# A change to a kernel

A Trainium2 kernel in raw Bass. Each change is traced through the code before it is run; then its result is given, and at the end why.

## The inputs

From the reference program:

~~~python
D_MODEL = 1024
BATCH = 1
SEQ = 128
DEPTH = 2
DEC_BATCH = 1
DEC_SEQ = 256
PAST_LEN = 128
GRID_W = 64
N_MIXERS = 2
N_HY = (DEPTH + 1) // 2
N_RG = DEPTH // 2
HY_ORDER = 2
HY_SHORT = 3
FILTER_BANDS = 16
FILTER_EMB = 1 + 2 * FILTER_BANDS
FILTER_HIDDEN = 64
FILTER_EPS = 1e-6
MIN_DECAY = math.log(1e-2) / 0.3
MAX_DECAY = math.log(1e-2) / 1.5
D_RNN = D_MODEL
RG_BLOCK = 256
RG_NBLOCKS = D_RNN // RG_BLOCK
RG_CONV = 4
RG_C = 8.0
N_EXPERTS = 16
N_GROUPS = 4
EXPERTS_PER_GROUP = N_EXPERTS // N_GROUPS
TOP_K = 2
D_EXPERT = 1024
MOE_BLOCK = 128
NORM_EPS = 1e-6
kernel_name = 'hybrid_hyena_rglru_moe_diffusion_step'
~~~

The reference program's inputs, by name, type and shape:

~~~text
x_prompt: float32 [1, 128, 1024]
x_sample: float32 [1, 256, 1024]
state_rglru: float32 [1, 1, 2, 1024]
c: float32 [1, 1024]
c_ctx: float32 [1024]
ada_w: float32 [2, 1024, 6144]
ada_b: float32 [2, 6144]
norm_mix: float32 [2, 1024]
norm_moe: float32 [2, 1024]
norm_final: float32 [1024]
hy_w_in: float32 [1, 1024, 3072]
hy_b_in: float32 [1, 3072]
hy_conv_w: float32 [1, 3, 3072]
hy_conv_b: float32 [1, 3072]
hy_f_w1: float32 [1, 33, 64]
hy_f_b1: float32 [1, 64]
hy_f_freq: float32 [1, 64]
hy_f_w2: float32 [1, 64, 64]
hy_f_b2: float32 [1, 64]
hy_f_w3: float32 [1, 64, 4096]
hy_f_skip: float32 [1, 2, 1024]
hy_w_out: float32 [1, 1024, 1024]
hy_b_out: float32 [1, 1024]
rg_w_in: float32 [1, 1024, 2048]
rg_b_in: float32 [1, 2048]
rg_conv_w: float32 [1, 4, 1024]
rg_conv_b: float32 [1, 1024]
rg_wa: float32 [1, 2, 4, 256, 256]
rg_ba: float32 [1, 2, 1024]
rg_wx: float32 [1, 2, 4, 256, 256]
rg_bx: float32 [1, 2, 1024]
rg_lambda: float32 [1, 2, 1024]
rg_w_out: float32 [1, 1024, 1024]
rg_b_out: float32 [1, 1024]
router_w: float32 [1024, 16]
router_bias: float32 [16]
moe_w1: float32 [2, 16, 1024, 1024]
moe_w3: float32 [2, 16, 1024, 1024]
moe_w2: float32 [2, 16, 1024, 1024]
~~~

## The kernel

This version passes the check below. Parts that the changes do not touch are left out, as marked.

~~~python
from contextlib import ExitStack
import collections
import math
import numpy as np
import concourse.bass as bass
from concourse import mybir
F32 = mybir.dt.float32
I32 = mybir.dt.int32
ALU = mybir.AluOpType
ACT = mybir.ActivationFunctionType
AX = mybir.AxisListType.X
P = 128
D = 1024
KD = D // P
CTX, LAT, GRID = 128, 256, 64
N = CTX + LAT
NT = N // P
TILES = ((0,), (1, 2))
HALF = 512
LAYERS, NE, NG = 2, 16, 4
SLOTS = 10
UNROLL = 2
WORDS = 4096
# ... lines 24 to 26 left out
BASE = 64
EXTRA = 32
NX = (N - BASE) // EXTRA
# ... lines 30 to 39 left out
BA, BX, ST, NMIX, NMOE = 0, 16, 32, 48, 64
# ... lines 41 to 51 left out
def constants():
# ... lines 53 to 65 left out
    for name, n in (("lat", LAT), ("ctx", CTX)):
        k = np.arange(n) if n == CTX else np.concatenate([np.arange(0, n, 2), np.arange(n - 1, 0, -2)])
        sign = (-1.0) ** k
        at = np.pi * (2 * k[None, :] + 1) * (2 * np.arange(n)[:, None] + 1) / (4 * n)
        plus, minus = np.cos(at) + sign * np.sin(at), np.cos(at) - sign * np.sin(at)
        half = n // 2
        both = np.stack([plus[:half], minus[:half]])
# ... lines 73 to 76 left out
        at = np.pi * (2 * k[None, :] + 1) * filter_times(n)[:, None] / (2 * n)
# ... lines 78 to 94 left out
    def __init__(self, engine, sem, base=0):
        self.engine, self.sem, self.base, self.n = engine, sem, base, 0
# ... lines 97 to 99 left out
        self.engine.wait_ge(self.sem, self.base + self.n)
PER = dict(sq=8, ss_mm=1, rms=1, rinv=1, rb_mm=1, nrm=8, hT_act=BY_ACT, hT_dve=KD - BY_ACT, ada_mm=12, o_mm=8, x_upd=8,
           rt_mm=3, rt_ev=1, rt_exp=1, rt_max=1, rt_mask=1, tok_mm=6, tok=6, route=1, pick=18, gpick=16,
           xT_mm=16, xT=16, w1_mm=16, w13_mm=16, sig=16, hid=16, gpT_mm=8, gpT=8, hidT_mm=16, hidT=16, w2_mm=16, yo=16,
# ... lines 104 to 119 stand in the diff
ADA = LAYERS * 24
X_AT, A_AT, FIRST_AT = (0, 1), (2, 3, 14), (2, 3, 14, 7, 8, 9, 0, 1)
K_AT, W_AT = 4 * PIECE, 10 * PIECE
ACC_AT = 15 * PIECE
# ... lines 124 to 133 left out
def plan():
    used, where = collections.Counter(), {}
    def take(key, slot, n=1):
        where[key] = (slot, used[slot] + 1)
        used[slot] += n
    for kind, n in stream():
        at = FIRST_AT[n] if kind == "ada" and n < 8 else A_AT[(n - 8) % 3] if kind == "ada" else \
# ... lines 141 to 150 left out
        for slot in range(SLOTS):
# ... lines 152 to 170 left out
    for u, (engine, key) in enumerate(order):
# ... lines 172 to 175 left out
def program(nc, A, y_prompt, y_sample, new_state):
    where, (pool, pool_order, pool_count) = plan(), pool_plan()
    with ExitStack() as ctx:
# ... lines 179 to 181 left out
        def S(name):
            if name not in sems:
                sems[name] = ctx.enter_context(nc.semaphore(name))
            return sems[name]
        halves = sb("halves", [P, SLOTS * WORDS])
        ring = halves[:, 0:SLOTS * WORDS].rearrange("p (s w) -> p s w", s=SLOTS)
# ... lines 188 to 192 left out
        RG = sb("RG", [P, HALF])[:, :]
# ... lines 194 to 200 left out
        VT = sb("VT", [P, 4, P])
# ... lines 202 to 204 left out
        small = sb("small", [P, 100])
        PS = ctx.enter_context(nc.psum_tensor("PS", [P, 8, HALF], F32))
        passes = small[0:1, 96:97]
# ... lines 208 to 249 left out
        counts_i = misc[0:1, 860:860 + 2 * NE].bitcast(I32)
        def cut(region, at, n):
            return region[:, at:at + n]
        pick = stack[:, 0, :].rearrange("p (t r) -> p t r", t=NT)
        gpick = cut(hT, 192, NT * P).rearrange("p (t r) -> p t r", t=NT)
        xT = cut(hT, 576, 2 * HALF).rearrange("p (i c m) -> p i c m", i=2, m=P)
        gpT = cut(hT, 1600, N)
        hid = cut(hT, 1984, HALF)
        hidT = cut(hT, 2496, HALF).rearrange("p (c m) -> p c m", m=P)
        yo = (cut(misc, 0, HALF), RG)
# ... lines 260 to 263 left out
        Xpick = cut(misc, 1088, NT * EXTRA).rearrange("p (t r) -> p t r", t=NT)
        Xgpick = cut(misc, 1184, NT * P).rearrange("p (t r) -> p t r", t=NT)
        Xxg = cut(misc, 1568, 256)
        XxT = cut(misc, 1824, 256).rearrange("p (c m) -> p c m", m=P)
        XgpT = cut(misc, 2080, N)
        Xhid = cut(misc, 2464, 256)
        XhidT = cut(pre[:, :, :].rearrange("p a n -> p (a n)"), 0, 256).rearrange("p (c m) -> p c m", m=P)
        Xyo = cut(misc, 2720, 256)
# ... lines 272 to 281 left out
        def _(sp):
            def load(key, src, dst, *released):
                for sem, value in released:
                    sp.wait_ge(S(sem), value)
                sp.dma_start(dst, src).then_inc(S(f"w_ready{where[key][0]}"), 16)
            def k8(slot):
                return ring[:, slot, :].rearrange("p (k n) -> p k n", k=8)
            def k4(slot):
                return ring[:, slot, :].rearrange("p (k n) -> p k n", k=4)
            sp.dma_start(hT[0:64, 640:1216], A["filter_in"]).then_inc(S("f_in"), 16)
            ada = [A["ada_w"][l].rearrange("(k p) n -> p k n", p=P) for l in range(LAYERS)]
            w_in = [A[name][0].rearrange("(k p) n -> p k n", p=P) for name in ("hy_w_in", "rg_w_in")]
            w_out = [A[name][0].rearrange("(k p) n -> p k n", p=P) for name in ("hy_w_out", "rg_w_out")]
            def columns(src, q):
                return src[:, :, q * HALF:(q + 1) * HALF]
# ... lines 297 to 299 left out
            sp.dma_start(xc[:, :, :], A["x"]).then_inc(S("x_in"), 16)
            def k_piece(key, k):
                at = int(where[key][0][5:]) * PIECE
                return halves[:, at:at + PIECE].rearrange("p (k n) -> p k n", k=k)
            for kind, n in stream():
                key = (kind, n)
                if kind == "ada":
                    if n >= 8:
                        sp.wait_ge(S("ada_mm"), n - 7 if n < 11 else n - 2)
                    k, g = n % 8, n % 24 // 8
                    sp.dma_start(k_piece(key, 1), ada[n // 24][:, k:k + 1, PIECE * g:PIECE * g + PIECE]) \
                        .then_inc(S(where[key][0]), 16)
                elif kind == "in":
                    if n < 2:
                        sp.wait_ge(S("ada_mm"), 7 + n)
                    else:
                        sp.wait_ge(S("in_mm0"), 2 * n - 2)
                    sp.dma_start(k_piece(key, 8), w_in[0][:, :, 256 * n:256 * n + 256]).then_inc(S(where[key][0]), 16)
                else:
                    if n < 3:
                        sp.wait_ge(S("ada_mm"), ADA)
# ... lines 321 to 334 stand in the diff
                def expert(c, e):
                    name, half = order[c]
                    n = w[name].shape[2] // 2
                    return w[name][:, l * NE:(l + 1) * NE][:, bass.ds(e, 1), n * half:n * half + n, :]
                def load_expert(c, r, e, *released):
# ... lines 340 to 349 stand in the diff
                        load_expert(c, r, e, ("w1_mm", before("w1_mm", l) + e - 1), ("x_w1_mm", X_BEGUN + passes))
# ... lines 351 to 358 stand in the diff
                    load_expert(3, 0, 0, ("pl_mm", pool["y", 2, 3][0] + 1))
                    load_expert(4, 0, 0, ("pl_mm", pool["y", 3, 3][0] + 1))
                    load_expert(5, 0, 0, ("z_done", UNITS))
                    load_expert(0, 1, 1, ("Y", NT * UNITS))
                    load_expert(0, 0, 0, ("o_mm", 8))
                    load_expert(1, 0, 0, ("o_mm", 8))
# ... lines 365 to 371 stand in the diff
                    load_expert(0, 0, 0, ("rg_done", 6))
                    load_expert(2, 0, 0, ("in_mm1", 12))
                    load_expert(3, 0, 0, ("in_mm1", 16))
                    load_expert(0, 1, 1, ("rg_done", 8))
                    load_expert(4, 0, 0, ("o_mm", 16))
                    load_expert(5, 0, 0, ("o_mm", 16))
# ... lines 378 to 392 stand in the diff
            a = nc.scalar
            act.dma_start(VT[:, :, :], A["vectors"]).then_inc(S("v_in"), 16)
            act.dma_start(cst[:, 0:NEARLY], A["cst"][:, 0:NEARLY]).then_inc(S("ones_in"), 16)
            act.dma_start(window, A["window"]).then_inc(S("win_in"), 16)
# ... lines 397 to 401 left out
            a.activation(pre[:, 0, 0:16], cond, ACT.Sigmoid).then_inc(S("c_sig"), 1)
            def emptied(key, dst):
                u = pool[key][0]
                act.wait_ge(S("pl_mm"), u + 1)
                a.activation(dst, PS[:, 3 + u % 5, 0:dst.shape[1]], ACT.Copy).then_inc(S("pl_act"), 1)
# ... lines 407 to 425 left out
            a.activation(stack[64:P, 1, :], stack[64:P, 0, :], ACT.Copy, scale=-1.0).then_inc(S("f_stack"), 1)
# ... lines 427 to 439 left out
            def table(function):
                a.activation(small[:, 99:100], eps, function).then_inc(S("table"), 1)
            def norm(tag, sem, value):
                if tag:
                    table(ACT.Sqrt)
# ... lines 445 to 450 stand in the diff
                        e = group * UNROLL + r
                        extra = act.value_load(counts_i[0:1, bass.ds(e, 1)], min_val=0, max_val=NX)
# ... lines 453 to 484 stand in the diff
                        emptied(("K", i, ft, r), spec[i][r][:, ft, :])
            def filter_abs(i):
                act.wait_ge(S("pl_dve"), pool["rows", i, NT - 1, 1][2])
                if i:
# ... lines 489 to 491 left out
            def ada_rows(g):
# ... lines 493 to 495 left out
                a.activation(RG, PS[:, 2, :], ACT.Copy).then_inc(S("rows_ev"), 1)
# ... lines 497 to 618 left out
            for l in range(LAYERS):
# ... lines 620 to 625 left out
                def token_tile(i):
                    act.wait_ge(S("tok_mm"), before("tok_mm", l) + i + 1)
                    a.activation(h[:, i // 2, i % 2 * HALF:i % 2 * HALF + HALF].rearrange("p (k c) -> p k c", k=4),
                                 PS[:, 2 + i, :].rearrange("p (c k) -> p k c", k=4), ACT.Copy).then_inc(S("tok"), 1)
                table(ACT.Exp)
                act.wait_ge(S("rt_mm"), before("rt_mm", l) + 1)
                a.activation(pre[:, 0, :], PS[:, 0, 0:N], ACT.Copy).then_inc(S("rt_ev"), 1)
# ... lines 633 to 645 left out
            for i in range(6):
                act.wait_ge(S("y_mm"), i + 1)
                half, t = Y_ORDER[i]
# ... lines 649 to 661 left out
        def _(pe):
            def mm(out, lhsT, rhs, start, stop):
                return nc.tensor.matmul(out, lhsT, rhs, start=start, stop=stop)
            def tr(out, in_):
                n = in_.shape[0]
                return nc.tensor.transpose(out, in_, ident[0:n, 0:n])
            def ready(key, more=0):
                slot, use = where[key]
                pe.wait_ge(S(f"w_ready{slot}"), 16 * use + more)
            def piece(key):
                sem, use = where[key]
                pe.wait_ge(S(sem), 16 * use)
                at = int(sem[5:]) * PIECE
# ... lines 675 to 703 left out
            def spectrum(i):
                lat = lags[:, 2 * CTX:].rearrange("p (k r f) -> p k r f", k=2, r=2)
                pe.wait_ge(S("pl_dve"), pool["rows", i, NT - 1, 1][2])
                for r, src in enumerate((fa, fb)):
                    bank = take(("K", i, 0, r))
                    mm(PS[:, bank, :], lags[:, CTX * r:CTX * r + CTX], src[:, 0, :], True, True).then_inc(S("pl_mm"), 1)
                for r, src in enumerate((fa, fb)):
                    for k in (1, 0):
                        bank = take(("K", i, 1 + k, r))
                        mm(PS[:, bank, :], lat[:, k, r, :], src[:, 1 + k, :], True, True).then_inc(S("pl_mm"), 1)
# ... lines 714 to 755 left out
            mm(PS[0:64, 1, 0:N], f_w1, features, True, True).then_inc(S("f_mm"), 1)
# ... lines 757 to 797 left out
            def mixer0():
                pe.wait_ge(S("f_sin"), 1)
                mm(PS[:, 1, 0:N], f_w2, f_h1, True, True).then_inc(S("f_mm"), 1)
# ... lines 801 to 850 left out
            def mixer1():
# ... lines 852 to 902 left out
                tr(PS[0:16, 0, 0:P], state_cols).then_inc(S("st_mm"), 1)
# ... lines 904 to 908 left out
            def token_tile(l, i):
                t, half = i // 2, i % 2
# ... lines 911 to 936 left out
            def chunk(rows, c):
                return rows[:, 2 * P * (c // 2):2 * P * (c // 2) + 2 * P].rearrange("p (c j) -> p j c", j=2)[:, c % 2, :]
            def gather(l, bank, groups, picked, width):
                m = P // groups
                for t in range(NT):
                    for g in range(groups):
                        last = mm(PS[m * g:m * g + m, bank, 0:width], picked[:, t, :],
                                  h[:, t, width * g:width * g + width], t == 0, t == NT - 1)
                return last
            def tokens_of_two(i):
                for c in range(4):
                    at = HALF * i + P * c
                    for t in range(NT):
                        last = mm(PS[:, TOKEN_BANKS[i], P * c:P * c + P], h[:, t, at:at + P], pick[:, t, :],
                                  t == 0, t == NT - 1)
                last.then_inc(S("xT_mm"), 1)
            def weight(r, c):
                return ring[:, moe_slot(r, c), :].rearrange("p (k n) -> p k n", k=4)
            def expert_layer(l):
                def arrived(c, r, group):
                    slot = moe_slot(r, c)
                    use = where["moe", l, slot][1]
                    if c < 4:
# ... lines 960 to 1002 stand in the diff
                    tokens_of_two(i)
                pe.wait_ge(S("route"), before("route", l) + 1)
                m = BASE
                def combine(k, bank):
                    g, c = k // 4, k % 4
                    mm(PS[:, bank, 0:N], yo[g][:, P * c:P * c + P], gpT, True, True).then_inc(S("c_mm"), 1)
                def passed(passes_done, bank):
                    at = [b for k, b in X_COMBINE].index(bank)
                    pe.wait_ge(S("x_acc"), X_ADDED - 8 + 8 * passes_done + at + 1)
                def spread(l, pair, passes_done, lo, hi):
                    for i in range(lo, hi):
                        bank = SPREAD_BANKS[i]
                        if i == 0:
                            pe.wait_ge(S("acc_done"), added(l, pair))
                        if bank in SPREAD_BANKS[:i]:
                            pe.wait_ge(S("acc_done"), added(l, pair, SPREAD_BANKS.index(bank) + 1))
                        else:
                            passed(passes_done, bank)
                        combine(COMBINE[i][0], bank)
                with pe.Fori(0, NE // UNROLL) as group:
                    for r in range(UNROLL):
                        e = group * UNROLL + r
# ... lines 1025 to 1030 stand in the diff
                                if k % 4 == 0:
                                    if b == 2 and r == 0:
                                        pe.wait_ge(S("xT"), before("xT", l) + 2 * group + half + 1)
                                    arrived(c, r, group)
                                for g in range(2):
                                    last = mm(PS[m * g:m * g + m, b, :], xT[:, half, k % 4, m * r:m * r + m],
# ... lines 1037 to 1090 stand in the diff
                    combine(k, bank)
            for l in range(LAYERS):
                if l == 0:
                    mixer0()
# ... lines 1095 to 1100 left out
            for i, (half, t) in enumerate(Y_ORDER):
                pe.wait_ge(S("acc_done"), added(LAYERS, 0) + 4 + 4 * half)
                bank = 2 + 2 * t + half
                for c in range(4):
                    last = tr(PS[:, bank, P * c:P * c + P], xc[:, 4 * half + c, P * t:P * t + P])
                last.then_inc(S("y_mm"), 1)
        @block.vector
        def _(dve):
# ... lines 1109 to 1117 left out
                            pre[:, 0, 0:16].rearrange("p (s k) -> p k s", s=2), ALU.mult).then_inc(S("c_ready"), 1)
            link(v.memset(passes, 0.0))
            v.memset(small[0:1, 93:94], 0.0).then_inc(S("acc_done"), ADDED)
            v.memset(small[0:1, 94:95], 0.0).then_inc(S("c_mm"), SPREAD)
# ... lines 1122 to 1127 stand in the diff
                dve.wait_ge(S("pl_mm"), u + 1)
                return 3 + u % 5
            def mod_columns(n):
                l, g = n // 3, n % 3
# ... lines 1132 to 1138 left out
            def norm_scale(tag):
                l = tag // 2
                sc_, at = ((SC1, NMIX), (SC2, NMOE))[tag % 2]
                weight = VT[:, 2, at + 8 * l:at + 8 * l + 8].unsqueeze(2).broadcast_to([P, KD, 2])
                v.scalar_tensor_tensor(MODA[:, tag, :, :], MOD[:, l, 8 * sc_:8 * sc_ + 8, :], 1.0, weight,
# ... lines 1144 to 1167 left out
            def norm_apply(tag):
                if tag % 2 == 0 and tag:
                    dve.wait_ge(S("acc_done"), ADDED + before("acc_done", tag // 2))
                dve.wait_ge(S("rb_mm"), tag + 1)
                for k in range(KD):
                    v.tensor_tensor(hT3[:, k, :], xc[:, k, :], PS[:, 1, 0:N], ALU.mult).then_inc(S("nrm"), 1)
# ... lines 1174 to 1375 left out
            def recurrence(j):
# ... lines 1377 to 1387 left out
                for c in range(2):
                    col = ST + 8 * d + 2 * n + c
                    for s, lo, hi in ((0, 0, CTX), (1, CTX, N)):
                        at = (lambda ap: ap[:, lo:hi]) if d == 0 else (lambda ap: ap[:, lo:hi][:, ::-1])
# ... lines 1392 to 1413 left out
            def mixer1():
# ... lines 1415 to 1435 left out
                v.memset(small[0:1, 94:95], 0.0).then_inc(S("rec_out"), 1)
# ... lines 1437 to 1516 left out
            def count_extras(l):
# ... lines 1518 to 1529 left out
                if l == 0:
                    v.memset(small[0:1, 97:98], 0.0).then_inc(S("x_acc"), X_ADDED)
                v.memset(small[0:1, 95:96], 0.0).then_inc(S("route"), 1)
                dve.wait_ge(S("route"), before("route", l) + 1)
            def expert_layer(l):
# ... lines 1535 to 1553 left out
                def add_output(l, pair, tiles, passes_done=None):
                    dve.wait_ge(S("acc_done"), added(l, pair))
                    if passes_done is not None:
                        dve.wait_ge(S("x_acc"), X_ADDED + 8 * passes_done)
                    for i, (k, bank) in enumerate(tiles):
                        dve.wait_ge(S("c_mm"), before("c_mm", l) + 8 * pair + i + 1)
                        add_expert(l, k, bank).then_inc(S("acc_done"), 1)
# ... lines 1561 to 1567 stand in the diff
                    dve.wait_ge(S("x_sig"), n + 1)
                    xch.link(v.tensor_tensor(Xhid, Xhid, PS[:, 4, 0:256], ALU.mult))
                    dve.wait_ge(S("x_w13_mm"), X_BEGUN + n + 1)
                    v.tensor_tensor(Xhid, Xhid, PS[:, 5, 0:256], ALU.mult).then_inc(S("x_hid"), 1)
                    dve.wait_ge(S("x_pick"), n + e + (NE * l + 1))
# ... lines 1573 to 1586 stand in the diff
                for r, column in enumerate((cols[:, 0:3], pcols)):
                    one_hot(pick[:, :, BASE * r:BASE * r + BASE], base_iota, column, None, BASE, "pick")
                count_extras(l)
                with dve.Fori(0, NE // UNROLL) as group:
                    for r in range(UNROLL):
                        e = group * UNROLL + r
                        ch = Chain(dve, S("moe_chain"), DVE_BASE_LINKS * (e + NE * l))
                        extra = dve.value_load(counts_i[0:1, bass.ds(e, 1)], min_val=0, max_val=NX)
                        done = dve.value_load(counts_i[0:1, NE:][0:1, bass.ds(e, 1)], min_val=0, max_val=2 * LAYERS * NX)
# ... lines 1596 to 1602 left out
                        dve.wait_ge(S("xT_mm"), before("xT_mm", l) + 2 * group + 2)
                        one_hot(pick[:, :, BASE * r:BASE * r + BASE], base_iota, pcols, None, BASE, "pick")
                        dve.wait_ge(S("sig"), before("sig", l) + e + 1)
                        ch.link(v.tensor_tensor(hid, hid, PS[:, 2, :], ALU.mult))
                        one_hot(gpick[:, :, BASE * r:BASE * r + BASE], base_iota, cols[:, 0:3], cols[:, 3:6], BASE,
# ... lines 1608 to 1628 stand in the diff
                else:
                    norm(2 * l)
                    mixer1()
                residual(l)
# ... lines 1633 to 1643 left out
                v.scalar_tensor_tensor(h[:, t, :], PS[:, 2 + 2 * t:4 + 2 * t, :].rearrange("p b n -> p (b n)"),
                                       rstd[:, t:t + 1], nf, ALU.mult, ALU.mult).then_inc(S("y_out"), 1)
Z_ORDER = ((0, 0), (0, 1), (1, 0), (2, 0), (1, 1), (2, 1))
COMBINE = ((0, 2), (4, 3), (1, 4), (5, 5), (2, 7), (6, 0), (3, 6), (7, 1))
# ... lines 1648 to 1654 stand in the diff
def laid_out(inputs, features):
    vectors = np.zeros((4, P, P), np.float32)
    def put(block, at, a):
        rows = np.asarray(a, np.float32).reshape(-1, P)
        vectors[block, at:at + rows.shape[0]] = rows
    for block, at, name in ((0, HB, "hy_b_in"), (0, HW, "hy_conv_w"), (0, HCB, "hy_conv_b"), (1, SKIP, "hy_f_skip"),
# ... lines 1661 to 1664 left out
        put(block, at, inputs[name])
# ... lines 1666 to 1674 left out
    filter_in[:, N + 64:N + 192] = np.tile(np.asarray(inputs["hy_f_w2"])[0], (1, 2))
    return np.ascontiguousarray(vectors.transpose(2, 0, 1)), \
        np.ascontiguousarray(x.T.reshape(KD, P, N).transpose(1, 0, 2)), router, filter_in
def kernel(**inputs):
# ... lines 1679 to 1684 left out
    A = {name: nc.dram_tensor(f"in_{name}", a.shape, F32, kind="ExternalInput").ap() for name, a in arrays.items()}
# ... lines 1686 to 1689 left out
~~~

## The check

Each version is built for the chip and then run in the instruction-level simulator with its race detector on. The run must end, and the outputs must be finite and agree with the reference within bounds. A version can fail by a data race, a semaphore race, a deadlock, NaN or inf, wrong values, a read of memory that it has not written, or a refusal by the build. The simulator fills memory that was never written with NaN and refuses most reads of bytes that still belong to an earlier tile.

## Change 1, to the kernel above

~~~diff
--- before.py
+++ after.py
@@ -104,16 +104,19 @@
            c_mm=64, acc_done=64)
 def before(name, index):
     return PER[name] * index
-MOE_RELEASE = ("w13_last", "w13_last", "w13_last", "w13_last", "w2_first", "w2_mm")
+MOE_RELEASE = ("w1_mm", "w1_mm", "w13_mm", "w13_mm", "w2_first", "w2_mm")
+X_RELEASE = ("x_w1_mm", "x_w1_mm", "x_w13_mm", "x_w13_mm", "x_w2_mm", "x_w2_mm")
 def moe_slot(r, c):
     return c + 6 * r if c < 4 else c
 def last_tiles(l):
     return sorted(COMBINE) if l == LAYERS - 1 else COMBINE
 def added(l, pair, tiles=0):
     return ADDED - 8 + before("acc_done", l) + 8 * pair + tiles
-def freed(l, slot):
-    c = slot % 6
-    return MOE_RELEASE[c], NE * l + (NE - 1 if slot < 4 else NE)
+def last_user(slot):
+    return NE - 2 if slot < 4 else NE - 1
+def freed(l, slot, passes):
+    c, e = slot % 6, last_user(slot)
+    return (MOE_RELEASE[c], NE * l + e + 1), (X_RELEASE[c], X_BEGUN + passes[e])
 ADDED, SPREAD, GATED, X_ADDED, X_BEGUN = 16, 8, 1, 9, 1
 DVE_BASE_LINKS, DVE_EXTRA_LINKS = 3, 2
 PIECE = 2048
@@ -321,14 +324,19 @@
                     else:
                         sp.wait_ge(S("in_mm0"), 22)
                     sp.dma_start(k_piece(key, 2), w_out[0][:, 2 * n:2 * n + 2, :]).then_inc(S(where[key][0]), 16)
+            def passes_to(e):
+                extra = sp.value_load(counts_i[0:1, bass.ds(e, 1)], min_val=0, max_val=NX)
+                done = sp.value_load(counts_i[0:1, NE:][0:1, bass.ds(e, 1)], min_val=0, max_val=2 * LAYERS * NX)
+                return extra + done
             for l in range(LAYERS):
                 if l:
+                    passes = {e: passes_to(e) for e in (NE - 2, NE - 1)}
                     for q in (2, 3, 0, 1):
                         slot = where["in", l, q][0]
-                        load(("in", l, q), columns(w_in[1], q), k8(slot), freed(l - 1, slot))
+                        load(("in", l, q), columns(w_in[1], q), k8(slot), *freed(l - 1, slot, passes))
                     for q, name in enumerate(("rg_wa", "rg_wx")):
                         load((name[3:], l), A[name][0].rearrange("d n (k p) c -> p (d n k) c", p=P),
-                             ring[:, 4 + q, :].rearrange("p (a c) -> p a c", a=16), freed(l - 1, 4 + q))
+                             ring[:, 4 + q, :].rearrange("p (a c) -> p a c", a=16), *freed(l - 1, 4 + q, passes))
                 w = {m: A[m].rearrange("l e (k p j) n -> p (l e) k (j n)", p=P, j=j)
                      for m, j in (("moe_w1", 4), ("moe_w3", 4), ("moe_w2", 2))}
                 order = (("moe_w1", 0), ("moe_w1", 1), ("moe_w3", 0), ("moe_w3", 1), ("moe_w2", 0), ("moe_w2", 1))
@@ -340,10 +348,6 @@
                     slot = moe_slot(r, c)
                     load(("moe", l, slot), expert(c, e), ring[:, slot, :].rearrange("p (o k n) -> p o k n", o=1, k=1 if c < 4 else 2),
                          *released)
-                def passes_to(e):
-                    extra = sp.value_load(counts_i[0:1, bass.ds(e, 1)], min_val=0, max_val=NX)
-                    done = sp.value_load(counts_i[0:1, NE:][0:1, bass.ds(e, 1)], min_val=0, max_val=2 * LAYERS * NX)
-                    return extra + done
                 def load_first_two(r, e):
                     passes = passes_to(e - 2)
                     for c in range(2):
@@ -351,8 +355,9 @@
                     for c in range(2, 4):
                         load_expert(c, r, e, ("w13_mm", before("w13_mm", l) + e - 1), ("x_w13_mm", X_BEGUN + passes))
                 def load_last(r, e):
+                    passes = passes_to(e - 1)
                     for c in range(4, 6):
-                        load_expert(c, r, e, (MOE_RELEASE[c], NE * l + e))
+                        load_expert(c, r, e, (MOE_RELEASE[c], NE * l + e), (X_RELEASE[c], X_BEGUN + passes))
                 if l == 0:
                     load_expert(3, 1, 1)
                     load_expert(2, 0, 0, ("pl_mm", pool["y", 1, 3][0] + 1))
@@ -365,7 +370,7 @@
                     load_expert(1, 1, 1, ("o_mm", 8))
                     load_expert(2, 1, 1, ("o_mm", 8))
                 else:
-                    load_expert(3, 1, 1, freed(l - 1, moe_slot(1, 3)))
+                    load_expert(3, 1, 1, *freed(l - 1, moe_slot(1, 3), passes))
                     load_expert(1, 0, 0, ("in_mm1", 8))
                     for q in range(2):
                         load(("out", l, q), w_out[l][:, 4 * q:4 * q + 4, :], k4(4 + q), ("rg_mm", 32))
@@ -378,15 +383,15 @@
                     load_expert(1, 1, 1, ("o_mm", 16))
                     load_expert(2, 1, 1, ("o_mm", 16))
                 sp.wait_ge(S("route"), before("route", l) + 1)
+                load_first_two(0, 2)
                 load_last(1, 1)
-                load_first_two(0, 2)
                 with sp.Fori(1, NE // UNROLL - 1) as group:
                     for r in range(UNROLL):
                         e = group * UNROLL + r
+                        load_first_two(1 - r, e + 1)
                         load_last(r, e)
-                        load_first_two(1 - r, e + 1)
+                load_first_two(1, NE - 1)
                 load_last(0, NE - 2)
-                load_first_two(1, NE - 1)
                 load_last(1, NE - 1)
         @block.scalar
         def _(act):
@@ -445,6 +450,16 @@
                 squares(tag, NORM_ORDER[tag], sem, value)
                 norm_root(tag)
                 modulate(tag)
+            def pass_tokens(n):
+                act.wait_ge(S("x_gpT_mm"), n + 1)
+                a.activation(XgpT, PS[:, 7, 0:N], ACT.Copy).then_inc(S("x_gpT"), 1)
+                act.wait_ge(S("x_xT_mm"), n + 1)
+                a.activation(XxT, PS[:, 1, 0:256].rearrange("p (c m) -> p c m", m=P), ACT.Copy).then_inc(S("x_xT"), 1)
+            def pass_units(n):
+                act.wait_ge(S("x_w1_mm"), X_BEGUN + n + 1)
+                a.activation(Xhid, PS[:, 4, 0:256], ACT.Sigmoid).then_inc(S("x_sig"), 1)
+                act.wait_ge(S("x_hT_mm"), n + 1)
+                a.activation(XhidT, PS[:, 7, 0:256].rearrange("p (c m) -> p c m", m=P), ACT.Copy).then_inc(S("x_hT"), 1)
             def expert_layer(l):
                 with act.Fori(0, NE // UNROLL) as group:
                     for r in range(UNROLL):
@@ -453,32 +468,36 @@
                         done = act.value_load(counts_i[0:1, NE:][0:1, bass.ds(e, 1)], min_val=0, max_val=2 * LAYERS * NX)
                         act.wait_ge(S("w1_mm"), before("w1_mm", l) + e + 1)
                         a.activation(hid, PS[:, 2, :], ACT.Sigmoid).then_inc(S("sig"), 1)
-                        with act.If(extra > 0):
-                            with act.Fori(0, extra) as j:
-                                n = done + j
-                                act.wait_ge(S("x_gpT_mm"), n + 1)
-                                a.activation(XgpT, PS[:, 7, 0:N], ACT.Copy).then_inc(S("x_gpT"), 1)
-                                act.wait_ge(S("x_xT_mm"), n + 1)
-                                a.activation(XxT, PS[:, 1, 0:256].rearrange("p (c m) -> p c m", m=P), ACT.Copy) \
-                                    .then_inc(S("x_xT"), 1)
-                                act.wait_ge(S("x_w1_mm"), X_BEGUN + n + 1)
-                                a.activation(Xhid, PS[:, 4, 0:256], ACT.Sigmoid).then_inc(S("x_sig"), 1)
-                                act.wait_ge(S("x_hT_mm"), n + 1)
-                                a.activation(XhidT, PS[:, 0, 0:256].rearrange("p (c m) -> p c m", m=P), ACT.Copy) \
-                                    .then_inc(S("x_hT"), 1)
-                        act.wait_ge(S("hidT_mm"), before("hidT_mm", l) + e + 1)
-                        a.activation(hidT, PS[:, 2, :].rearrange("p (c m) -> p c m", m=P), ACT.Copy) \
-                            .then_inc(S("hidT"), 1)
-                        if r:
+                        def units_turned():
+                            act.wait_ge(S("hidT_mm"), before("hidT_mm", l) + e + 1)
+                            a.activation(hidT, PS[:, 2, :].rearrange("p (c m) -> p c m", m=P), ACT.Copy) \
+                                .then_inc(S("hidT"), 1)
+                        def next_tokens():
                             with act.If(group < NE // UNROLL - 1):
                                 for i, bank in enumerate(TOKEN_BANKS):
                                     act.wait_ge(S("xT_mm"), before("xT_mm", l) + 2 * group + i + 3)
                                     a.activation(xT[:, i, :, :], PS[:, bank, :].rearrange("p (c m) -> p c m", m=P), ACT.Copy) \
                                         .then_inc(S("xT"), 1)
-                        if r:
+                        def gates_turned():
                             act.wait_ge(S("gpT_mm"), before("gpT_mm", l) + group + 1)
                             act.wait_ge(S("c_mm"), SPREAD + before("c_mm", l) + 8 * group)
                             a.activation(gpT, PS[:, 3, 0:N], ACT.Copy).then_inc(S("gpT"), 1)
+                        with act.If(extra > 0):
+                            pass_tokens(done)
+                            units_turned()
+                            pass_units(done)
+                            if r:
+                                next_tokens()
+                                gates_turned()
+                            with act.If(extra > 1):
+                                with act.Fori(1, extra) as j:
+                                    pass_tokens(done + j)
+                                    pass_units(done + j)
+                        with act.If(extra < 1):
+                            units_turned()
+                            if r:
+                                next_tokens()
+                                gates_turned()
             def spectrum(i):
                 for ft in (0, 2):
                     for r in range(2):
@@ -960,43 +979,48 @@
                         pe.wait_ge(S(f"w_ready{slot}"), 16 * use + group * 16)
                     else:
                         pe.wait_ge(S(f"w_ready{slot}"), 16 * (use + r) + group * 32)
-                def extra_pass(r, group, e, n):
-                    m, width = EXTRA, 256
+                XM, WIDTH = EXTRA, 256
+                def pass_gather(r, group, e, n):
                     pe.wait_ge(S("x_pick"), n + e + (NE * l + 1))
-                    pe.wait_ge(S("acc_done"), added(l, group, 8 * r))
+                    pe.wait_ge(S("acc_done"), added(l, group, 8))
                     pe.wait_ge(S("x_acc"), X_ADDED + 8 * n)
-                    gather(l, 0, 4, Xpick, width).then_inc(S("x_G_mm"), 1)
+                    gather(l, 0, 4, Xpick, WIDTH).then_inc(S("x_G_mm"), 1)
                     for t in range(NT):
                         last = tr(PS[:, 7, P * t:P * t + P], Xgpick[:, t, :])
                     last.then_inc(S("x_gpT_mm"), 1)
+                def pass_tokens(n):
                     pe.wait_ge(S("x_xg"), n + 1)
                     for c in range(2):
                         last = tr(PS[:, 1, P * c:P * c + P], Xxg[:, P * c:P * c + P])
                     last.then_inc(S("x_xT_mm"), 1)
+                def pass_first_two(r, n):
                     pe.wait_ge(S("x_xT"), n + 1)
                     for b, at, done_sem in ((4, 0, "x_w1_mm"), (5, 2, "x_w13_mm")):
                         for k in range(KD):
                             for g in range(4):
-                                last = mm(PS[m * g:m * g + m, b, 0:width], XxT[:, k % 2, m * (k // 2):m * (k // 2) + m],
-                                          weight(r, at + k // 4)[:, k % 4, width * g:width * g + width], k == 0, k == KD - 1)
+                                last = mm(PS[XM * g:XM * g + XM, b, 0:WIDTH],
+                                          XxT[:, k % 2, XM * (k // 2):XM * (k // 2) + XM],
+                                          weight(r, at + k // 4)[:, k % 4, WIDTH * g:WIDTH * g + WIDTH], k == 0, k == KD - 1)
                         last.then_inc(S(done_sem), 1)
+                def pass_units(n):
                     pe.wait_ge(S("x_hid"), n + 1)
+                    pe.wait_ge(S("x_gpT"), n + 1)
                     for c in range(2):
-                        last = tr(PS[:, 0, P * c:P * c + P], chunk(Xhid, c))
+                        last = tr(PS[:, 7, P * c:P * c + P], chunk(Xhid, c))
                     last.then_inc(S("x_hT_mm"), 1)
+                def pass_last(r, n):
                     pe.wait_ge(S("x_hT"), n + 1)
                     for k in range(KD):
-                        arrived(4 + k // 4, r, group)
                         for g in range(4):
-                            last = mm(PS[m * g:m * g + m, 6, 0:width], XhidT[:, k % 2, m * (k // 2):m * (k // 2) + m],
-                                      weight(r, 4 + k // 4)[:, k % 4, width * g:width * g + width], k == 0, k == KD - 1)
+                            last = mm(PS[XM * g:XM * g + XM, 1, 0:WIDTH],
+                                      XhidT[:, k % 2, XM * (k // 2):XM * (k // 2) + XM],
+                                      weight(r, 4 + k // 4)[:, k % 4, WIDTH * g:WIDTH * g + WIDTH], k == 0, k == KD - 1)
                     last.then_inc(S("x_w2_mm"), 1)
+                def pass_combine(n):
                     pe.wait_ge(S("x_yo"), n + 1)
-                    pe.wait_ge(S("x_gpT"), n + 1)
-                    pe.wait_ge(S("hid"), before("hid", l) + e + 1)
                     for k, bank in X_COMBINE:
                         g, kk = k // 2, k % 2
-                        mm(PS[:, bank, 0:N], Xyo[m * g:m * g + m, P * kk:P * kk + P], XgpT[m * g:m * g + m, :],
+                        mm(PS[:, bank, 0:N], Xyo[XM * g:XM * g + XM, P * kk:P * kk + P], XgpT[XM * g:XM * g + XM, :],
                            True, True).then_inc(S("x_c_mm"), 1)
                 pe.wait_ge(S("pick"), before("pick", l) + UNROLL)
                 for i in range(2):
@@ -1025,6 +1049,7 @@
                         extra = pe.value_load(counts_i[0:1, bass.ds(e, 1)], min_val=0, max_val=NX)
                         done = pe.value_load(counts_i[0:1, NE:][0:1, bass.ds(e, 1)], min_val=0, max_val=2 * LAYERS * NX)
                         for b, at, done_sem in ((2, 0, "w1_mm"), (3, 2, "w13_mm")):
+                            passed(done, b)
                             for k in range(KD):
                                 half = k // 4
                                 c = at + half
@@ -1037,54 +1062,85 @@
                                               weight(r, c)[:, k % 4, HALF * g:HALF * g + HALF], k == 0, k == KD - 1)
                             last.then_inc(S(done_sem), 1)
                         pe.wait_ge(S("yo"), GATED + before("yo", l) + e)
-                        with pe.If(extra > 0):
-                            with pe.Fori(0, extra) as j:
-                                extra_pass(r, group, e, done + j)
-                        if r:
-                            with pe.If(group < NE // UNROLL - 1):
-                                pe.wait_ge(S("pick"), before("pick", l) + e + 3)
-                                passed(done + extra, TOKEN_BANKS[0])
-                                tokens_of_two(0)
-                        else:
-                            with pe.If(group > 0):
-                                spread(l, group, done + extra, 0, 4)
-                        pe.wait_ge(S("hid"), before("hid", l) + e + 1)
-                        passed(done + extra, 2)
-                        for c in range(4):
-                            last = tr(PS[:, 2, P * c:P * c + P], chunk(hid, c))
-                            if c == 0:
-                                last.then_inc(S("w13_last"), 1)
-                        last.then_inc(S("hidT_mm"), 1)
-                        if r:
-                            with pe.If(group < NE // UNROLL - 1):
-                                passed(done + extra, TOKEN_BANKS[1])
-                                tokens_of_two(1)
+                        def units_turned():
+                            pe.wait_ge(S("hid"), before("hid", l) + e + 1)
+                            for c in range(4):
+                                last = tr(PS[:, 2, P * c:P * c + P], chunk(hid, c))
+                            last.then_inc(S("hidT_mm"), 1)
+                        def gates_turned():
                             pe.wait_ge(S("gpick"), before("gpick", l) + e + 1)
-                            passed(done + extra, 3)
                             for t in range(NT):
                                 last = tr(PS[:, 3, P * t:P * t + P], gpick[:, t, :])
                             last.then_inc(S("gpT_mm"), 1)
-                        else:
-                            with pe.If(group > 0):
-                                spread(l, group, done + extra, 4, KD)
-                        passed(done + extra, 6)
-                        pe.wait_ge(S("acc_done"), added(l, group, SPREAD_BANKS.index(6) + 1))
-                        pe.wait_ge(S("hidT"), before("hidT", l) + e + 1)
-                        for k in range(KD):
-                            half = k // 4
-                            if k % 4 == 0:
-                                arrived(4 + half, r, group)
-                            for g in range(2):
-                                last = mm(PS[m * g:m * g + m, 6, :], hidT[:, k % 4, m * half:m * half + m],
-                                          weight(r, 4 + half)[:, k % 4, HALF * g:HALF * g + HALF], k == 0, k == KD - 1)
-                            if k == 3:
-                                last.then_inc(S(MOE_RELEASE[4]), 1)
-                        last.then_inc(S("w2_mm"), 1)
-                        if r:
-                            pe.wait_ge(S("gpT"), before("gpT", l) + group + 1)
-                        else:
-                            passed(done + extra, 3)
-                            pe.wait_ge(S("acc_done"), added(l, group, 8))
+                        def second_matrix():
+                            passed(done, 6)
+                            pe.wait_ge(S("acc_done"), added(l, group, SPREAD_BANKS.index(6) + 1))
+                            pe.wait_ge(S("hidT"), before("hidT", l) + e + 1)
+                            for k in range(KD):
+                                half = k // 4
+                                if k % 4 == 0:
+                                    arrived(4 + half, r, group)
+                                for g in range(2):
+                                    last = mm(PS[m * g:m * g + m, 6, :], hidT[:, k % 4, m * half:m * half + m],
+                                              weight(r, 4 + half)[:, k % 4, HALF * g:HALF * g + HALF], k == 0, k == KD - 1)
+                                if k == 3:
+                                    last.then_inc(S(MOE_RELEASE[4]), 1)
+                            last.then_inc(S("w2_mm"), 1)
+                        with pe.If(extra > 0):
+                            if not r:
+                                with pe.If(group > 0):
+                                    spread(l, group, done, 0, KD)
+                            pass_gather(r, group, e, done)
+                            units_turned()
+                            pass_tokens(done)
+                            pass_first_two(r, done)
+                            second_matrix()
+                            pass_units(done)
+                            if r:
+                                with pe.If(group < NE // UNROLL - 1):
+                                    pe.wait_ge(S("pick"), before("pick", l) + e + 3)
+                                    tokens_of_two(0)
+                                    tokens_of_two(1)
+                            pass_last(r, done)
+                            if r:
+                                gates_turned()
+                                pe.wait_ge(S("gpT"), before("gpT", l) + group + 1)
+                            pe.wait_ge(S("yo"), GATED + before("yo", l) + e + 1)
+                            pass_combine(done)
+                            with pe.If(extra > 1):
+                                with pe.Fori(1, extra) as j:
+                                    pass_gather(r, group, e, done + j)
+                                    pass_tokens(done + j)
+                                    pass_first_two(r, done + j)
+                                    pass_units(done + j)
+                                    pass_last(r, done + j)
+                                    pass_combine(done + j)
+                        with pe.If(extra < 1):
+                            if r:
+                                with pe.If(group < NE // UNROLL - 1):
+                                    pe.wait_ge(S("pick"), before("pick", l) + e + 3)
+                                    passed(done, TOKEN_BANKS[0])
+                                    tokens_of_two(0)
+                            else:
+                                with pe.If(group > 0):
+                                    spread(l, group, done, 0, 4)
+                            units_turned()
+                            if r:
+                                with pe.If(group < NE // UNROLL - 1):
+                                    passed(done, TOKEN_BANKS[1])
+                                    tokens_of_two(1)
+                                gates_turned()
+                            else:
+                                with pe.If(group > 0):
+                                    spread(l, group, done, 4, KD)
+                            second_matrix()
+                            if r:
+                                pe.wait_ge(S("gpT"), before("gpT", l) + group + 1)
+                            else:
+                                pe.wait_ge(S("acc_done"), added(l, group, 8))
+                extra = pe.value_load(counts_i[0:1, NE - 1:NE], min_val=0, max_val=NX)
+                done = pe.value_load(counts_i[0:1, 2 * NE - 1:2 * NE], min_val=0, max_val=2 * LAYERS * NX)
+                pe.wait_ge(S("x_acc"), X_ADDED + 8 * (done + extra))
                 pe.wait_ge(S("yo"), GATED + before("yo", l + 1))
                 pe.wait_ge(S("acc_done"), added(l, NE // UNROLL))
                 for k, bank in last_tiles(l):
@@ -1122,6 +1178,7 @@
             v.memset(small[0:1, 95:96], 0.0).then_inc(S("yo"), GATED)
             v.memset(small[0:1, 97:98], 0.0).then_inc(S("x_w1_mm"), X_BEGUN)
             v.memset(small[0:1, 98:99], 0.0).then_inc(S("x_w13_mm"), X_BEGUN)
+            v.memset(small[0:1, 92:93], 0.0).then_inc(S("x_w2_mm"), X_BEGUN)
             link(v.memset(eps, EPS))
             def source(key):
                 u = pool[key][0]
@@ -1561,7 +1618,7 @@
                 def extra_picks():
                     one_hot(Xpick, extra_iota, xcols[:, 0:3], None, EXTRA, "x_pickA")
                     one_hot(Xgpick, extra_iota, xcols[:, 0:3], xcols[:, 3:6], EXTRA, "x_pick")
-                def extra_pass(group, r, e, n):
+                def pass_units(e, n):
                     xch = Chain(dve, S("x_chain"), DVE_EXTRA_LINKS * n)
                     dve.wait_ge(S("x_G_mm"), n + 1)
                     v.tensor_copy(Xxg, PS[:, 0, 0:256]).then_inc(S("x_xg"), 1)
@@ -1573,14 +1630,15 @@
                     dve.wait_ge(S("x_gpT_mm"), n + 1)
                     xch.link(v.tensor_scalar(xcols[:, 0:3], xcols[:, 0:3], -float(EXTRA), None, ALU.add))
                     extra_picks()
-                    dve.wait_ge(S("x_w2_mm"), n + 1)
-                    v.tensor_copy(Xyo, PS[:, 6, 0:256]).then_inc(S("x_yo"), 1)
-                    dve.wait_ge(S("acc_done"), added(l, group, 8 * r))
+                    assert xch.n == DVE_EXTRA_LINKS
+                def pass_added(group, n):
+                    dve.wait_ge(S("x_w2_mm"), X_BEGUN + n + 1)
+                    v.tensor_copy(Xyo, PS[:, 1, 0:256]).then_inc(S("x_yo"), 1)
+                    dve.wait_ge(S("acc_done"), added(l, group, 8))
                     dve.wait_ge(S("x_acc"), X_ADDED + 8 * n)
                     for i, (k, bank) in enumerate(X_COMBINE):
                         dve.wait_ge(S("x_c_mm"), 8 * n + i + 1)
                         add_expert(l, k, bank).then_inc(S("x_acc"), 1)
-                    assert xch.n == DVE_EXTRA_LINKS
                 take(cols[:, 0:3], rankm, 0)
                 take(cols[:, 3:6], gates, 0)
                 link(take(pcols, rankm, 1))
@@ -1608,21 +1666,28 @@
                                 "gpick")
                         dve.wait_ge(S("w13_mm"), before("w13_mm", l) + e + 1)
                         v.tensor_tensor(hid, hid, PS[:, 3, :], ALU.mult).then_inc(S("hid"), 1)
-                        with dve.If(extra > 0):
-                            with dve.Fori(0, extra) as j:
-                                extra_pass(group, r, e, done + j)
                         if not r:
                             with dve.If(group > 0):
-                                add_output(l, group, [(k, bank) for (k, _), bank in zip(COMBINE, SPREAD_BANKS)], done + extra)
-                        dve.wait_ge(S("x_pick"), done + extra + e + (NE * l + 1))
+                                add_output(l, group, [(k, bank) for (k, _), bank in zip(COMBINE, SPREAD_BANKS)], done)
+                        with dve.If(extra > 0):
+                            pass_units(e, done)
                         dve.wait_ge(S("gpick"), before("gpick", l) + e + 1)
                         dve.wait_ge(S("w2_mm"), before("w2_mm", l) + e + 1)
                         dve.wait_ge(S("c_mm"), SPREAD + before("c_mm", l) + 8 * group)
                         for g in range(2):
                             last = v.tensor_copy(yo[g][BASE * r:BASE * r + BASE, :], PS[BASE * g:BASE * g + BASE, 6, :])
                         last.then_inc(S("yo"), 1)
+                        with dve.If(extra > 0):
+                            pass_added(group, done)
+                            with dve.If(extra > 1):
+                                with dve.Fori(1, extra) as j:
+                                    pass_units(e, done + j)
+                                    pass_added(group, done + j)
+                        dve.wait_ge(S("x_pick"), done + extra + e + (NE * l + 1))
                         assert ch.n == DVE_BASE_LINKS, ch.n
-                add_output(l, NE // UNROLL, last_tiles(l))
+                extra = dve.value_load(counts_i[0:1, NE - 1:NE], min_val=0, max_val=NX)
+                done = dve.value_load(counts_i[0:1, 2 * NE - 1:2 * NE], min_val=0, max_val=2 * LAYERS * NX)
+                add_output(l, NE // UNROLL, last_tiles(l), done + extra)
             for l in range(LAYERS):
                 if l == 0:
                     mixer0()
@@ -1648,7 +1713,7 @@
 Y_ORDER = ((0, 0), (0, 1), (0, 2), (1, 0), (1, 1), (1, 2))
 SPREAD_BANKS = (6, 4, 5, 7, 1, 0, 3, 4)
 TOKEN_BANKS = (0, 5)
-X_COMBINE = ((0, 6), (2, 4), (4, 0), (6, 5), (1, 7), (3, 1), (5, 2), (7, 3))
+X_COMBINE = ((0, 2), (2, 6), (4, 4), (6, 7), (1, 1), (3, 0), (5, 5), (7, 3))
 _INS = ["ada_w", "norm_final", "hy_w_in", "hy_f_w3", "hy_w_out", "rg_w_in", "rg_wa", "rg_wx", "rg_w_out", "moe_w1",
         "moe_w3", "moe_w2"]
 _OUTS = [(1, CTX, D), (1, LAT, D), (1, 1, 2, D)]
~~~

### Trace

1. Hunks in order.
 - Release tables: `MOE_RELEASE`, new `X_RELEASE`, `last_user`, `freed` now returns two pairs.
 - SP: `passes_to` hoisted; `freed(..., passes)` unpacked; `load_last` gains a pass wait; `load_first_two` now precedes `load_last`.
 - ACT: first extra pass interleaved with the base path; `XhidT` read from bank 7.
 - PE: pass split into pieces; banks 0, 7, 1, 4, 5, 7, 1; `passed(done, b)` before banks 2 and 3; separate `extra > 0` and `extra < 1` paths; final `x_acc` wait.
 - DVE: memset `small[0:1, 92:93]` preloads `x_w2_mm` by 1; pass split in `pass_units` and `pass_added`.
 - `X_COMBINE` has a new bank order.

2. Do the weight releases cover all readers? Slots 0-3 (r=0) and 6-9 (r=1) are read by base `w1_mm`/`w13_mm` and by `pass_first_two`. `load_first_two(r, e)` waits `w1_mm` >= before + e-1 (experts 0..e-2 done) and `x_w1_mm` >= 1 + passes(e-2), which is done+extra of expert e-2. Slots 4 and 5 are read by expert e-1; `load_last` now waits `w2_first`/`w2_mm` >= NE*l+e and `x_w2_mm` >= 1 + passes(e-1). `pass_last` reads both slots and increments once per pass. These cover.

3. `freed(l-1, slot, passes)`: `last_user(slot)` gives 14 for slot < 4, 15 otherwise. Slot 4 is r-shared, user 15; slots 6-9 have r=1, user 15. `c = slot % 6` maps 6..9 to 0..3. Slot 0: (`w1_mm`, 16*0+15), expert 14 finished. Slot 4: (`w2_first`, 16). Consistent. The counts: `passes` is read by SP at l=1 before the next `count_extras`; `counts_i` values are layer 0's. SP's last explicit wait was `route` of layer 0, so they are written. Does DVE overwrite them for layer 1 before SP reads? Layer 1's `count_extras` needs mixer 1, which needs these loads. The reads precede those loads on SP's queue. Ordered through data.

4. SP reorder: `load_first_two(0, 2)` before `load_last(1, 1)`. First waits `w1_mm` >= 1, `w13_mm` >= 1, `x_w1_mm` >= 1+passes(0), `x_w13_mm` alike. With extra(0) >= 2, the second pass of expert 0 needs `x_c_mm`, `yo` etc. of expert 0, whose slot 4/5 weights were loaded earlier (expert 0). So no need for `load_last(1,1)`. In the loop e=2: `load_first_two(1, 3)` waits on expert 1's passes, which need expert 1's slots 4/5: loaded by `load_last(1,1)` before. e: `load_first_two(e+1)` waits on e-1, whose `load_last(e-1)` precedes. Tail: `load_first_two(1, 15)` waits on 13; `load_last(14)`, `load_last(15)`. Does expert 14 sit in slots loaded? The loop's last e=13 loads first two for 14. Good.
 But does PE of expert e need `load_first_two(e+1)` earlier? No: within one expert only its own weights are used.

5. The PE order when extra > 0, r=0, group 0. Base w1 into bank 2 and w13 into bank 3, after `passed(done, 2)`: index of 2 in the new order is 0, so `x_acc` >= 9-8+8*done+1. done=0: >= 2, preload 9, satisfied. Bank 3 index 7: >= 9+8*done. This means all adds of earlier passes. Also base banks 2/3: for r=0, bank 3 carries a spread combine of the previous group at index 6; for expert 1 the wait `added(l, group, 8)` closes on expert 0's path. In extra > 0 with r=0, `pass_gather` waits `added(l, group, 8)`, so also holds. Bank 3 for spread itself: index 6 uses bank 3, `passed`: >= 9+8*done; but does bank 3 still hold w13 until DVE multiplies `hid`? Spread bank 3 is written before `hid` is waited on explicitly in the new extra path (`spread(0, KD)` before `units_turned`).

6. That question followed: in spread(0..8), i=0 waits `acc_done` >= `added(l, pair)`, i.e. 16-8+64l+8*group. i=6 bank 3: not in `SPREAD_BANKS[:6]` = (6,4,5,7,1,0), so only `passed`. i=7 bank 4 waits on `added(l, pair, 2)`: acc_done for tile 1. DVE issues add_output only after `v.tensor_tensor(hid, hid, PS[:, 3, :])` on its queue, yet i=6 precedes i=7. So PE can write bank 3 while DVE reads it for `hid`, unless another wait orders it. In the earlier version spread(0,4) came first, then the `hid` wait, then spread(4, KD). In the new no-extra path, that order persists: spread 0-4, `units_turned` waits `hid`, then 4-8. In the extra path `spread(l, group, done, 0, KD)` runs with no `hid` wait first.

7. Other waits between w13 and combine i=6: `yo` >= GATED + before + e is expert e-1's. i=0 waits added(l, group): preload 16 gives, for group 1, l=0: 8+8=16, met by the preload; for group g, the previous group's adds. The combine operands `yo`, `gpT` come from the previous group. i=1..5: banks 4, 5, 7, 1, 0, only `passed(done, ...)`, earlier passes. `SPREAD_BANKS[0]`=6, i=0 too. No wait on the present `hid`.

8. Is the overlap real? PE issues w13 (16 matmuls of 512 into bank 3), then combines 0..6 of 384 columns. DVE meanwhile waits `sig` (after w1), does `hid` multiply on bank 2, then `gpick` one_hots, then waits `w13_mm`, then reads bank 3. The seventh combine starts about six 384-column matmuls after w13_mm; fp32 matmuls of 384 columns take some hundreds of ns to a few µs in all, while DVE's read of 512 fp32 PSUM elements takes about (512+120)/0.96, some 660 ns, per the Trainium skill's VectorE page. Timing may well avoid an overlap, but nothing orders them; a race detector that follows semaphores would see it. `COMBINE[6]` is (6, 0), so k=6 into bank 3, rows all 128, columns 0:384: the same bytes as the `hid` read.

9. Is there an ordering by transitivity through `x_acc` or `acc_done`? `passed(done, 3)` needs `x_acc` >= 9+8*done, produced in `pass_added` of earlier experts, which DVE runs before the current expert's `hid`. `acc_done` at i=0 likewise is the previous group's. So neither covers the current `hid` multiply. The direct wait, `hid`, is in `units_turned`, after spread. The path needs group > 0, r=0 and extra > 0: some even expert from 2 up with more than 64 tokens. With 384 tokens, top 2 of 16 experts, the mean is 48; overflow past 64 among experts 2, 4, ..., 14 over two layers is plausible, and the extra machinery suggests it occurs.

10. Remaining places. Extra gather into bank 0: after `added(...,8)` all spread tiles are consumed. Bank 7: gpT transposed, ACT copies to `XgpT`, `pass_units` waits `x_gpT` before reusing it. Bank 1: `XxT` is read by ACT; `pass_last` follows `x_hT`, later on ACT's queue. Bank 5 for `tokens_of_two(1)` follows `x_hid`, which closes the read of bank 5; bank 0 follows `x_xg`, waited on in `pass_tokens`. `pass_combine` writes 2 (hidT read before, `second_matrix` waits `hidT`), 6 (`yo` + e + 1 waited), 4 (`x_hid`), 7 (`x_hT`), 1 (`x_yo`), 3: for r=0 `hid` was waited. Bank 0 and 5 after tokens with r=1: the combine writes banks 0 and 5 while ACT copies `xT`; ACT's `next_tokens` comes before `gates_turned`, and PE waits `gpT` first, so that closes.

11. Deadlock check for r=1: ACT order is pass_tokens, units_turned, pass_units, next_tokens, gates; PE produces gather, hidT, xT, w1, second, hT, tokens, pass_last, gates. Consistent. DVE's `add_output` precedes `pass_units`, and PE's spread precedes the gather: consistent. The `pick` wait (e+3) is supplied by DVE's one_hots before `hid`. No cycle appears.

12. Weighing: most accesses close. The riskiest one does not: the spread combine into bank 3 against DVE's `hid` read of `PS[:, 3, :]`. It depends on routing taking an even expert of group > 0 past 64 tokens, and on the detector seeing an unordered pair. The forecast is a data race, short of certainty on those two counts.

Verdict before the run: it fails with a data race (chance of passing: 22 in 100).

### Result

The version failed with a data race.

~~~text
PsumBankConflict: PSUM bank conflict (core 0): DVE READ(PS) and the earlier PE WRITE(PS) both use PSUM bank 3, partitions 0-31, and nothing orders them: the earlier instruction is PE instruction #1166 and engine DVE is only synchronized with PE instructions through #1159.
Prior Instruction I-3452 :  PE Matmult wait:S[x_acc]>=R[PE_tmp_3396] out=[dt.float32@PS_set+1536:[[4096, 128], [1, 384]]] in=[dt.float32@hT_set+1600:[[3072, 128], [1, 384]], dt.float32@misc_set+384:[[3072, 128], [1, 128]]] start_tensor_calc=True stop_tensor_calc=True tile_size=(128, 128) tile_position=(0, 0)  update:S[c_mm]++1
Current Instruction I-6992 : DVE TensorTensor wait:S[w13_mm]>=R[DVE_tmp_6981] out=[dt.float32@hT_set+1984:[[3072, 128], [1, 512]]] in=[dt.float32@hT_set+1984:[[3072, 128], [1, 512]], dt.float32@PS_set+1536:[[4096, 128], [1, 512]]] op=AluOpType.mult  update:S[hid]++1
~~~

## Trying a fix

Step 6 found this: instruction I-3452 is its combine `i=6` (`x_acc` wait, bank 3, 384 columns), and I-6992 is the `hid` multiply on DVE. PE #1166 lies beyond DVE's #1159. The `hid` wait must precede that combine, as on the `extra < 1` path.

~~~diff
--- before.py
+++ after.py
@@ -1090,5 +1090,7 @@
                             if not r:
                                 with pe.If(group > 0):
-                                    spread(l, group, done, 0, KD)
+                                    spread(l, group, done, 0, 4)
+                                    pe.wait_ge(S("hid"), before("hid", l) + e + 1)
+                                    spread(l, group, done, 4, KD)
                             pass_gather(r, group, e, done)
                             units_turned()
~~~

Combines 4 to 7, including the one into bank 3, now follow DVE's read of that bank. DVE multiplies `hid` before `add_output`, so the new wait needs nothing that PE issues later, and no cycle arises. The other bank reuses on the extra path close by printed waits. The remaining risk is a second fault on that path which the early stop hid, or one resting on left-out lines. Chance of passing: 80 in 100.

The patched version passed the check.

The passing run confirms that the `hid` wait before combine 4 removes the conflict on bank 3, and no second failure shows in this check; the patched version was not run on a chip. The patch cures the fault. It gives up letting combines 4 and 5 start before the `hid` multiply is done, though only `i=6` needed the new wait. Combine 7 was already held: its wait for `added(l, pair, 2)` counts adds that DVE makes after that multiply. Splitting `spread` at 6 instead of 4 would leave combines 4 and 5 free; that was not run.

## Why change 1 failed

The rule is the message's: two engines may not use one PSUM bank and the same partitions with nothing ordering them. Before the change, the `hid` wait between `spread(..., 0, 4)` and `spread(..., 4, KD)` supplied that order.

On a chip (not run) this harms: the Trainium skill's PSUM page says an overlapping TensorE write and VectorE read raise `PSUM_COLLISION`. If the write lands first, `hid` multiplies combine output instead of the w13 product.

The trace in hindsight. The forecast was right, with the true cause. Step 6 decided it, finding no `hid` wait before i=6; step 7 ruled out the other waits, step 9 the transitive ones.

Step 8 is false in "`COMBINE[6]` is (6, 0), so k=6": entry 6 is `(3, 6)`, so k=3, as the message's `misc_set+384` bears out. Step 10's "`XxT` is read by ACT" is false: ACT reads bank 1 and writes `XxT`. Step 3's "SP's last explicit wait was `route`" is false: the later loads wait on `w1_mm`, `w2_mm` and others; its `count_extras` point also rests on left-out lines.

The failing run settles both doubts of step 12: routing reached that branch, and the detector reported the pair. The patched version's pass agrees that no other fault of the change shows in this check.

To carry over. When a change splits one instruction sequence into separate branches, check that in each branch some wait still orders every reuse of a PSUM bank after another engine's last access to it; here the `hid` wait between the two halves of `spread` was lost in one branch.
